# A change to a kernel

A Trainium2 kernel in raw Bass. Each change is traced through the code before it is run; then its result is given, and at the end why.

## The inputs

From the reference program:

~~~python
D_MODEL = 1024
BATCH = 1
SEQ = 256
DEPTH = 1
A_HEADS = 8
A_KV_HEADS = 2
A_HEAD_DIM = 64
IDX_HEADS = 8
IDX_DIM = 64
TOPK_MAX = 256
B_HEADS = 8
B_HEAD_DIM = 64
A_WIDTH = A_HEADS * A_HEAD_DIM
B_WIDTH = B_HEADS * B_HEAD_DIM
MIX_WIDTH = A_WIDTH + B_WIDTH
A_KV_WIDTH = A_KV_HEADS * A_HEAD_DIM
IDX_Q_WIDTH = IDX_HEADS * IDX_DIM
IN_SPLITS = (A_WIDTH, A_KV_WIDTH, A_KV_WIDTH, IDX_Q_WIDTH, IDX_DIM, IDX_HEADS,
             B_WIDTH, B_WIDTH, B_WIDTH, B_HEADS)
IN_COLS = sum(IN_SPLITS)
Q_BLOCK = 128
N_GROUPS = 4
EXPERTS_PER_GROUP = 8
N_EXPERTS = N_GROUPS * EXPERTS_PER_GROUP
TOPK_EXPERT = 2
D_FF_EXPERT = D_MODEL // 4
N_MOD = 6
EPS = 1e-6
HG_HEADS = 4
HG_KDIM = 128
HG_VDIM = 128
HG_WIDTH = HG_HEADS * HG_KDIM
CHUNK = 32
LRU_WIDTH = 512
LRU_BLOCKS = 8
LRU_BLOCK_DIM = LRU_WIDTH // LRU_BLOCKS
CONV_WIDTH = 4
LRU_C = 8.0
D_MIX = HG_WIDTH + LRU_WIDTH
D_IN = 4 * HG_WIDTH + 2 * LRU_WIDTH
D_FF = -(-8 * D_MODEL // (3 * 256)) * 256
def setup_inputs(seed=0):
    out = dict(first_inputs(seed))
    for name, value in second_inputs(seed + 1).items():
        if name != "x":
            out[name + "_2"] = value
    return out
def setup_inputs(seed=0):
    import zlib
    import numpy as np
    out = dict(_drawn_inputs(seed))
    spreads = {}
    factors = {'g_mix': 2.753,
     'g_out_a': 8.0,
     'g_out_b': 8.0,
     'g_ffn': 7.174,
     'b_group': 8.0,
     'b_router': 8.0,
     'g_final': 15.637,
     'mix_norm_w_2': 3.579,
     'hg_norm_w_2': 24.143,
     'lru_ba_2': 55.975,
     'lru_bx_2': 40.81,
     'ffn_norm_w_2': 13.013,
     'final_norm_w_2': 7.468,
     'conv_b_2': 5.985}
    for name, (base, spread) in spreads.items():
        noise = np.random.default_rng([zlib.crc32(name.encode()), seed]).standard_normal(out[name].shape)
        drawn = base * np.exp(spread * noise) if base else spread * noise
        out[name] = __import__('jax').numpy.asarray(drawn.astype(out[name].dtype))
    for name, factor in factors.items():
        out[name] = (out[name] * factor).astype(out[name].dtype)
    return out
~~~

## The kernel

This version passes the check below. Parts that the changes do not touch are left out, as marked.

~~~python
from contextlib import ExitStack
import concourse.bass as bass
from concourse import mybir
F32 = mybir.dt.float32
I32 = mybir.dt.int32
U32 = mybir.dt.uint32
ALU = mybir.AluOpType
ACT = mybir.ActivationFunctionType
AX = mybir.AxisListType
ENG = mybir.EngineType
P = 128
L = 256
BLK = L // P
D = 1024
KT = D // P
# ... lines 16 to 19 left out
TOPK = min(256, L // 4)
IN_COLS = 2896
AQ, AK, AV, IQ, IK, IW, BQ, BK, BV, BF = 0, 512, 640, 768, 1280, 1344, 1352, 1864, 2376, 2888
GROUPS, PER_GROUP = 4, 8
EXPERTS = GROUPS * PER_GROUP
FE = 256
PAIRS = 2 * L
WIN = 64
WINDOWS = PAIRS // WIN
TEAMS = EXPERTS // 2
COLS = PAIRS + WIN
HG = 4
CHUNK = 32
CHUNKS = L // CHUNK
CONV = 4
LRU_C = 8.0
D_FF = 2816
FT = D_FF // P
TAKEN = -3.4e38
NEG = -1.0e30
BIG = 3.0e38
SLOTS = 4
SLOT_F = KT * 776
ADA_FIRST = 2 * D
ADA_HALF = D
ADA_AT = [2048, 2816, 3584, 4352, 5120, 5888, 6144]
ADA_N = len(ADA_AT) - 1
PE_K = 5
Q = 32
IN_WIDTH = (584, 520, 512, 512, 768)
IN_UNITS = (5, 9, 13, 17, 23)
FFN_STEP = 3
FFN_N = -(-FT // FFN_STEP)
DOWN_STEP = 6
DOWN_N = -(-FT // DOWN_STEP)
HOMES = SLOTS + 2
LATE = ([("expert", e, 4 if e % HOMES == HOMES - 1 else 2) for e in range(EXPERTS)]
        + [("in2", c, 2) for c in range(4)]
        + [("out2", c, 1) for c in range(2)] + [("ffn", c, 2) for c in range(FFN_N)]
        + [("down", c, 1) for c in range(DOWN_N)])
NUMBER = {(kind, c): n for n, (kind, c, _) in enumerate(LATE)}
ADA0_OWN = ("scale 0", "scale 3", "scale 5", "scale 7", "shift 5")
XT_BANK = (2, 3, 1, 5)
STD = {"tok": 1, "b": 2, "a": 3, 3: 4, 2: 5, 4: 6, 6: 7}
SSQ = {"b": 1, "a": 2, 3: 3, 2: 4, 4: 5, 6: 6}
SUMS = {"b": 1, "a": 2, "g": 3, "x": 4, "ffn": 5, "out": 6}
SIGMOID = {"f": 1, "q": 2, "gelu": 3, "g": 4}
FOR_ACT = {"last_diff": 1, "half_power": 2, "gelu_in": 3}
SQUARED = {2: 0, 4: 2, 6: 4}
SCALED = {3: 0, 2: KT, 4: 2 * KT, 5: 3 * KT}
GROUP_COLS = 8
FIRST_TILES = 6
ROUTE_COLS = GROUP_COLS + EXPERTS
ORDER = ([("ada0", 0, 3, 0), ("ada0", 3, 2, 1), ("ada0", 7, 1, 2), ("in", 0, 1, 3), ("ada", 0, 1, 0), ("in", 1, 1, 1), ("in", 2, 2, 2), ("ada", 1, 1, 0), ("in", 3, 2, 3),
          ("ada", 2, 1, 1), ("ada", 3, 1, 0), ("in", 4, 1, 2), ("ada", 4, 1, 1), ("ada", 5, 1, 0),
          ("out", 0, 1, 1), ("out", 1, 1, 3)]
         + [(kind, c, dmas, n % HOMES if kind == "expert" else (n + 2) % SLOTS) for n, (kind, c, dmas) in enumerate(LATE)])
SLOT, ARRIVED = {}, {}
_counts = [0] * HOMES
for _kind, _c, _dmas, _slot in ORDER:
# ... lines 80 to 86 stand in the diff
for _rows, _list in ((PA_ROWS, [("c", 8), ("b_ada", 48), ("g_mix", 8), ("g_ffn", 8), ("g_final", 8)]),
                     (PB_ROWS, [("g_out_a", 4), ("g_out_b", 4), ("mix2", 8), ("ffn2", 8), ("final2", 8),
                                ("lb0", 4), ("lb1", 4), ("hg_norm", 1), ("conv_w", 16), ("conv_b", 4),
                                ("lru_ba", 4), ("lru_bx", 4), ("lru_a", 4)])):
    _at = 0
    for _name, _k in _list:
        _rows[_name] = (_at, _at + _k)
        _at += _k
PA_N = 80
N_CONST, N_PAR_A, N_PAR, N_WR = 11, 5, 16, 5
PB_N = 73
class Count:
    def __init__(self):
        self.n = 0
    def up(self, k=1):
        self.n += k
        return self.n
def build(nc, x, c, w_ada, b_ada, g_mix, w_in, b_forget, g_out_a, g_out_b, w_out, g_ffn, w_group,
          b_group, w_router, b_router, w_gate, w_up, w_down, g_final, mix_norm_w_2, w_in_2, hg_lb_2,
          hg_norm_w_2, conv_w_2, conv_b_2, lru_wa_2, lru_ba_2, lru_wx_2, lru_bx_2, lru_a_2, w_out_2,
          ffn_norm_w_2, w_gate_up_2, w_down_2, final_norm_w_2, out):
    with ExitStack() as ctx:
        def sb(name, shape, dt=F32):
            return ctx.enter_context(nc.sbuf_tensor(name, shape, dt))
        def sem(name):
            return ctx.enter_context(nc.semaphore(name))
        ring = sb("ring", [P, SLOTS, SLOT_F])
        xT = sb("xT", [P, KT, L])
        hs = sb("hs", [P, 2, KT, L])
        hT, sq = hs[:, 0], hs[:, 1]
        mixT = sb("mixT", [P, KT, L])
        tok = sb("tok", [P, BLK, D])
        ident = sb("ident", [P, P])
        ones = sb("ones", [P, P])
        tri = sb("tri", [P, L])
        parA = sb("parA", [P, PA_N])
        parB = sb("parB", [P, PB_N])
        mod = sb("mod", [P, 48])
        gains = sb("gains", [P, 2, KT])
        silu_c = sb("silu_c", [P, KT])
        rstd = sb("rstd", [P, 2, L])
        small = sb("small", [P, 64])
        arena = sb("arena", [P, 15760])
        wins_i = sb("wins_i", [1, WINDOWS, TEAMS], I32)
        flag_i = sb("flag_i", [1, 1], I32)
        idx_u = sb("idx_u", [P, 2, BLK, 8], U32)
        def cut(at, *shape):
            n = 1
            for s in shape:
                n *= s
            v = arena[:, at:at + n]
            if len(shape) == 2:
                v = v.rearrange("p (a b) -> p a b", b=shape[1])
            if len(shape) == 3:
                v = v.rearrange("p (a b c) -> p a b c", b=shape[1], c=shape[2])
            return v
        qA = cut(0, 4, L)
        qI = cut(1024, 4, L)
        qB = cut(2048, 4, L)
        kB = cut(3072, 4, L)
# ... lines 147 to 175 left out
        xw = cut(4608, 2 * KT, WIN).rearrange("p (u k) n -> p u k n", u=2)
# ... lines 177 to 183 left out
        put = cut(8192, 2 * BLK, 2, WIN).rearrange("p (u b) h r -> p u b h r", u=2)
        put_two = cut(14240, BLK, 2, WIN)
        own_rows = sb("own_rows", [P, WINDOWS, TEAMS])[:]
        turned = cut(10240, 2, 512)
        put_both = cut(8192, 2 * BLK, 3, WIN).rearrange("p (u b) h r -> p u b h r", u=2)
        act_turned = cut(10240, 2, FE)
        put_turned = ((cut(10752, L), cut(11008, L)), (cut(8960, L), cut(13312, L)))
        y_low = (cut(9216, 512), rstd[:].rearrange("p a t -> p (a t)"))
        y_high = (cut(9728, 512), cut(14752, 512))
# ... lines 193 to 273 left out
        team_n = piece(304, TEAMS)
        first_n = piece(320, TEAMS)
# ... lines 276 to 288 left out
        ps = ctx.enter_context(nc.psum_tensor("ps", [P, 8, 512], F32))
# ... lines 290 to 333 left out
        put_done, put_taken, last_halves = sem("put_done"), sem("put_taken"), sem("last_halves")
        w_y_done, w_comb_done = sem("w_y_done"), sem("w_comb_done")
        comb_done, comb_taken = sem("comb_done"), sem("comb_taken")
# ... lines 337 to 359 left out
        def ada_columns(c):
            n, m = ada_width(c) // P, ADA_AT[c] // P
            return slice(384 + 6 * c, 384 + 6 * c + n), slice(m, m + n)
# ... lines 363 to 377 left out
        def _(sp):
# ... lines 379 to 481 left out
            for team in range(HOMES // 2, TEAMS):
                sp.wait_ge(gate_up_used, team - HOMES // 2 + 1)
                if team == TEAMS - 1:
# ... lines 485 to 530 left out
        def _(pool):
# ... lines 532 to 590 left out
            for g, w in enumerate((lru_wa_2, lru_wx_2)):
                for odd in range(2):
                    q = slice(64 * odd, 64 * odd + 64)
# ... lines 594 to 596 left out
        def _(pe):
# ... lines 598 to 614 left out
            def quarters(bank, lhsT, rhs, first=False, last=False):
                n = rhs.shape[1] // 4
                for g in range(4):
                    mm = pe.matmul(ps[Q * g:Q * g + Q, bank, 0:n], lhsT=lhsT, rhs=rhs[:, n * g:n * g + n], start=first,
                                   stop=last, skip_group_check=True)
# ... lines 620 to 720 left out
            def dots(j, done):
                if done:
                    pe.wait_ge(dots_taken, 2 * done)
                for qb, keys, o in ((slice(0, P), slice(0, P), slice(0, P)), (slice(P, L), slice(0, L), slice(P, NK))):
                    for half in range(2):
                        q = slice(64 * half, 64 * half + 64)
# ... lines 727 to 766 left out
            for q in (slice(0, HEADS), slice(64, 64 + HEADS)):
# ... lines 768 to 771 left out
            def pair(p, half):
                q = slice(64 * half, 64 * half + 64)
# ... lines 774 to 778 left out
            def logits_of(p):
# ... lines 780 to 783 left out
                for o, qb, keys in ((slice(0, P), 0, slice(0, P)), (slice(P, NK), 1, slice(0, L))):
# ... lines 785 to 788 left out
                    if p < 4:
                        for half in range(2):
                            q = slice(64 * half, 64 * half + 64)
# ... lines 792 to 802 left out
            def values(p):
# ... lines 804 to 806 left out
                for b, o in ((0, slice(0, L)), (1, slice(P, L))):
# ... lines 808 to 870 left out
            def out_b(m):
                w = weights("out", m // 4, KT, 512)
                for k in range(4, KT):
                    last = pe.matmul(ps[:, m // 2, (m % 2) * L:(m % 2 + 1) * L], lhsT=w[:, k, (m % 4) * P:(m % 4 + 1) * P],
                                     rhs=mixT[:, k, :], start=m % 2 == 0 and k == 4, stop=k == KT - 1,
                                     skip_group_check=True)
                if m % 2:
                    last.then_inc(ob_done, 1)
            def out_a(m):
                w = weights("out", m // 4, KT, 512)
                for k in range(4):
                    last = pe.matmul(ps[:, 4 + m // 2, (m % 2) * L:(m % 2 + 1) * L],
                                     lhsT=w[:, k, (m % 4) * P:(m % 4 + 1) * P], rhs=mixT[:, k, :],
                                     start=m % 2 == 0 and k == 0, stop=k == 3, skip_group_check=True)
# ... lines 885 to 901 left out
            def out_part(kind, ch, half, tiles, last_of=None):
                w = weights(kind, ch, KT, 512)
                for m in tiles:
                    o = ps[:, m // 2, (m % 2) * L:(m % 2 + 1) * L]
                    for k in range(4 * half, 4 * half + 4):
                        last = pe.matmul(o, lhsT=w[:, k, (m % 4) * P:(m % 4 + 1) * P], rhs=mixT[:, k, :],
                                         start=last_of is None and m % 2 == 0 and k % 4 == 0,
                                         stop=last_of is not None and k % 4 == 3, skip_group_check=True)
                    if last_of is not None:
                        last.then_inc(mo_done, 1)
                        if m == tiles[-1]:
                            pe.wait_ge(mo_done, last_of)
                            pe.sem_inc(chunk_used, 1)
# ... lines 915 to 957 left out
            pe.matmul(ps[:, 7, 0:64], lhsT=strict[:], rhs=chosen, start=True, stop=False, skip_group_check=True)
            pe.matmul(ps[:, 7, 32:96], lhsT=ones[:], rhs=first, start=False, stop=False, skip_group_check=True)
            pe.matmul(ps[:, 7, 64:96], lhsT=ones[:], rhs=R_chosen[:, 1, :], start=False, stop=True,
                      skip_group_check=True).then_inc(rank_done, 1)
# ... lines 962 to 973 left out
            def gate_up(n, u, first=False, late=False):
                for k in range(KT):
# ... lines 976 to 979 left out
                    for h in range(2):
                        last = pe.matmul(ps[WIN * h:WIN * (h + 1), 0, :].rearrange("p (g n) -> p g n", g=2),
# ... lines 982 to 985 left out
                for b in range(BLK):
                    pe.transpose(ps[:, 1, FE + b * P:FE + (b + 1) * P], put[:, u, b].rearrange("p h r -> p (h r)"), ident[:])
                for f in range(2):
                    last = pe.transpose(ps[:, 1, f * P:(f + 1) * P], act_e[:, f * P:(f + 1) * P], ident[:])
                return last
            def down(n, u):
                for h in range(2):
                    pe.wait_ge(down_there[(2 * n + h) % HOMES], DOWN_THERE[2 * n + h])
                for k in range(2):
                    for h in range(2):
                        at = k * P + WIN * h
                        for half in range(2):
                            last = pe.matmul(ps[WIN * half:WIN * (half + 1), 2, :], lhsT=turned[:, u, at:at + WIN],
                                             rhs=expert_down(2 * n + h)[:, k, half * 512:(half + 1) * 512],
                                             start=k == 0 and h == 0, stop=k == 1 and h == 1)
                return last
            def combine(u, tiles):
                for j in tiles:
                    for half in range(2):
                        q, t = slice(WIN * half, WIN * (half + 1)), j + 4 * half
                        last = pe.matmul(ps[:, 4 + t // 2, (t % 2) * L:(t % 2 + 1) * L], lhsT=y_sb[q, j * P:(j + 1) * P],
                                         rhs=turned[q, u, FE:FE + L], start=False, stop=False, skip_group_check=True)
                return last
            def clear_banks():
                pe.wait_ge(gather_taken_a, 4)
                pe.wait_ge(gather_taken_v, 4)
                for j in range(4):
                    pe.matmul(ps[:, 4 + j, 0:8], lhsT=ones[:], rhs=turned[:, 1, 0:8], start=True, stop=False,
                              skip_group_check=True)
            def weights_there(n):
                for e in (2 * n, 2 * n + 1):
                    pe.wait_ge(arrived[e % HOMES], ARRIVED["expert", e])
            def last_halves_there():
                pe.wait_ge(last_halves, 64)
            def turn_act(n):
                for f in range(2):
                    last = pe.transpose(ps[:, 1, f * P:(f + 1) * P], act_e[:, f * P:(f + 1) * P], ident[:])
                last.then_inc(turn_done, 1)
            def turn_puts(m):
                for high in range(2):
                    for b in range(BLK):
                        last = pe.transpose(ps[:, 3, high * L + b * P:high * L + (b + 1) * P],
                                            put_both[:, m % 2, b, high:high + 2, :].rearrange("p h r -> p (h r)"), ident[:])
                last.then_inc(put_done, 1)
            def down_joined(n):
                u = n % 2
                for h in range(2):
                    pe.wait_ge(down_there[(2 * n + h) % HOMES], DOWN_THERE[2 * n + h])
                for h in range(2):
                    for k in range(2):
                        at = k * P + WIN * h
                        for half in range(2):
                            lo = (half ^ u) * 512
                            last = pe.matmul(ps[WIN * half:WIN * (half + 1), 2, :], lhsT=act_turned[:, u, at:at + WIN],
                                             rhs=expert_down(2 * n + h)[:, k, lo:lo + 512],
                                             start=k == 0 and h == 0, stop=k == 1 and h == 1)
                last.then_inc(chunk_used, 2)
            def combine_joined(m, tiles):
                for t in tiles:
                    y, p = (y_high if t // 4 else y_low)[m % 2], put_turned[m % 2][t // 4]
# ... lines 1046 to 1051 stand in the diff
                weights_there(n)
                gate_up(n, u, late=n == TEAMS - 1).then_inc(gu_done, 1)
                if u:
                    turn_puts(m)
                else:
                    pe.wait_ge(y_taken, 2 * n + 1)
                    pe.wait_ge(put_taken, m)
                    combine_joined(m - 1, JOINED[0:3])
                pe.wait_ge(act_ready, n + 2)
                turn_act(n)
                if n > 1:
                    combine_joined(m - 1, JOINED[5:8] if u else JOINED[3:5])
                pe.wait_ge(y_taken, 2 * n + 1)
                pe.wait_ge(turn_taken, n + 1)
                down_joined(n)
            def second_block():
                unit2 = Count()
                def bank2():
                    u = unit2.up() - 1
                    if u >= 8:
                        pe.wait_ge(u2_taken, u - 3)
                    elif u >= 4:
                        pe.wait_ge(u2_first, u - 3)
                    return ps[:, u % 4, :]
                def features2(ch, lo):
                    w = weights("in2", ch, KT, 768)
                    product(bank2()[:, 0:L], lambda k: w[:, k, lo:lo + P], lambda k: hT[:, k, :]).then_inc(u2_done, 1)
                def chunk2_used(units):
                    pe.wait_ge(u2_done, units)
                    pe.sem_inc(chunk_used, 1)
                chunk_there("in2", 0)
                w = weights("in2", 0, KT, 768)
                for i in range(4):
                    o = bank2()
                    for n, k in enumerate(JOINED):
                        if i == 0:
                            pe.wait_ge(raw_ready, n + 1)
                        last = pe.matmul(o[:, 0:L], lhsT=w[:, k, i * P:(i + 1) * P], rhs=h_raw[:, k, :], start=n == 0,
                                         stop=n == KT - 1)
                    last.then_inc(u2_done, 1)
                    if i == 1:
                        pe.wait_ge(sums_ready, SUMS["g"])
                        pe.wait_ge(comb_taken, KT)
                        pe.matmul(ps[:, 5, 0:L], lhsT=ones[:], rhs=sum_gsq, start=True, stop=True).then_inc(ssq_ready, 1)
                    if i == 2:
                        pe.wait_ge(sums_ready, SUMS["x"])
                        pe.matmul(ps[:, 6, 0:L], lhsT=ones[:], rhs=sum_sq, start=True, stop=True).then_inc(ssq_ready, 1)
                o = bank2()
                for k in range(KT):
                    pe.wait_ge(scaled, SCALED[3] + k + 1)
                    last = pe.matmul(o[:, 0:L], lhsT=w[:, k, 512:640], rhs=hT[:, k, :], start=k == 0, stop=k == KT - 1)
                last.then_inc(u2_done, 1)
                features2(0, 640)
                chunk2_used(6)
                chunk_there("in2", 1)
                features2(1, 0)
                features2(1, P)
                pe.wait_ge(std_ready, STD[2])
                pe.wait_ge(xc_ready, 4)
                pe.wait_ge(lru_there, 16 * 4)
# ... lines 1112 to 1131 left out
                for b in range(BLK):
                    t = slice(b * P, (b + 1) * P)
# ... lines 1134 to 1140 left out
                def chunk_states(chunks):
                    for ch in chunks:
                        b, r = divmod(ch, P // CHUNK)
                        rows = slice(CHUNK * r, CHUNK * (r + 1))
                        if ch >= 4:
                            pe.wait_ge(state_ready, ch - 3)
                        for h in range(HG):
                            n = slice(h * P, (h + 1) * P)
# ... lines 1149 to 1163 left out
                for h in range(HG):
                    n = slice(h * P, (h + 1) * P)
                    o = ps[:, 4 + h // 2, (h % 2) * L:(h % 2 + 1) * L]
                    for b in range(BLK):
                        pe.matmul(o[:, b * P:(b + 1) * P], lhsT=v_[:, b, n], rhs=sc_[:, b, h, :],
                                  start=h % 2 == 0 and b == 0, stop=False, skip_group_check=True)
                    for ch in range(1, CHUNKS):
                        t = slice(ch * CHUNK, (ch + 1) * CHUNK)
                        last = pe.matmul(o[:, t], lhsT=state(ch)[:, n], rhs=raw_q[:, h, t], start=False,
                                         stop=ch == CHUNKS - 1, skip_group_check=True)
# ... lines 1174 to 1191 left out
                for t in range(FT):
# ... lines 1193 to 1206 left out
                            last = pe.matmul(ps[:, t % 4, half * L:(half + 1) * L], lhsT=w[:, k, at:at + P],
                                             rhs=hT[:, k, :], start=k == 0, stop=k == KT - 1)
                    last.then_inc(ffn_done, 1)
                    if t == 1:
                        pe.wait_ge(sums_ready, SUMS["ffn"])
                        pe.matmul(ps[:, 6, 0:L], lhsT=ones[:], rhs=sq[:, 0, :], start=True, stop=True).then_inc(ssq_ready, 1)
                    if i == 0 and t:
                        pe.wait_ge(ffn_done, t)
                        pe.sem_inc(chunk_used, 1)
                    if t == FT - 1:
                        pe.wait_ge(ffn_done, FT)
                        pe.sem_inc(chunk_used, 1)
                def down_product(t, j, last=False):
                    ch, i = divmod(t, DOWN_STEP)
                    w = weights("down", ch, min(DOWN_STEP, FT - ch * DOWN_STEP), D)
                    return pe.matmul(ps[:, 4 + j // 2, (j % 2) * L:(j % 2 + 1) * L], lhsT=w[:, i, j * P:(j + 1) * P],
                                     rhs=ffn[:, t, :], start=t == 0 and j % 2 == 0, stop=t == FT - 1, skip_group_check=True)
                def turn_out(k):
                    pe.wait_ge(scaled, SCALED[5] + k + 1)
                    for b in range(BLK):
                        pe.transpose(ps[:, 2 * b + k // 4, (k % 4) * P:(k % 4 + 1) * P], hT[:, k, b * P:(b + 1) * P], ident[:])
                first_late = (DOWN_N - 1) * DOWN_STEP
                for t in range(first_late):
                    if t % DOWN_STEP == 0:
                        chunk_there("down", t // DOWN_STEP)
                    pe.wait_ge(ffn_taken, t + 1)
                    for j in range(KT):
                        last = down_product(t, j)
                    if t % DOWN_STEP == DOWN_STEP - 1:
                        last.then_inc(chunk_used, 1)
                chunk_there("down", DOWN_N - 1)
                pe.wait_ge(ffn_taken, FT)
                for i in range(4):
                    for t in range(first_late, FT):
                        for j in (2 * i, 2 * i + 1):
                            last = down_product(t, j)
                    last.then_inc(down_done, 1)
                    if i:
                        turn_out(2 * i - 2)
                        turn_out(2 * i - 1)
                turn_out(6)
                turn_out(7)
                pe.wait_ge(sums_ready, SUMS["out"])
                pe.wait_ge(sq_ready, SQUARED[6] + 4)
                for k in (0, 6, 7):
                    for b in range(BLK):
                        last = pe.matmul(ps[:, 4, b:b + 1], lhsT=sq[:, k, b * P:(b + 1) * P], rhs=ones[:, 0:1],
                                         start=k == 0 and b == 0, stop=k == KT - 1, skip_group_check=True)
                last.then_inc(ssq_ready, 1)
            pe.wait_ge(windows_ready, 2)
            pe.wait_ge(pad_ready, 5)
            too_many = pe.value_load(flag_i[0:1, 0:1], min_val=0, max_val=1)
            with pe.If(too_many < 1):
                gather()
                weights_there(0)
                gate_up(0, 0, first=True).then_inc(gu_done, 1)
                clear_banks()
                pe.wait_ge(act_ready, 2)
                turn_act(0)
                pe.wait_ge(turn_taken, 1)
# ... lines 1267 to 1276 stand in the diff
                clear_banks()
                for team in range(TEAMS):
                    weights_there(team)
                    if team == TEAMS - 1:
                        last_halves_there()
                    with pe.Fori(0, WINDOWS) as w:
                        n = w + team * WINDOWS
                        pe.wait_ge(windows_copied, n + 1)
                        gate_up(team, 0).then_inc(gu_done, 1)
                        pe.wait_ge(act_ready, n + 2)
                        turn(0).then_inc(turn_done, 1)
                        pe.wait_ge(turn_taken, n + 1)
                        down(team, 0).then_inc(w_y_done, 1)
                        pe.wait_ge(y_taken, n + 2)
                        combine(0, range(4)).then_inc(w_comb_done, 1)
# ... lines 1292 to 1298 stand in the diff
            def rows(tile, names, name):
                lo, hi = names[name]
                return hT[lo:hi, tile, 0:P]
            def rows_b(name):
                lo, hi = PB_ROWS[name]
                return mixT[lo:hi, 0, 0:P]
            for name, v in (("c", c[0]), ("b_ada", b_ada[0]), ("g_mix", g_mix[0]), ("g_ffn", g_ffn[0]),
                            ("g_final", g_final)):
                act.dma_start(rows(0, PA_ROWS, name), v.rearrange("(k p) -> k p", p=P)).then_inc(par_a_there, 16)
            def load_par_b(*names):
                for name, v in names:
                    act.dma_start(rows_b(name), v.rearrange("(k p) -> k p", p=P)).then_inc(par_there, 16)
            def std_of(i, n, bank=6, parts=1):
                act.wait_ge(ssq_ready, SSQ[i])
                act.activation(rstd[:].rearrange("p a t -> p (a t)")[:, 0:parts * L], ps[:, bank, 0:parts * L],
                               ACT.Sqrt, scale=1.0 / n, bias=EPS).then_inc(std_ready, 1)
            act.wait_ge(x_there, 16)
            for b in range(BLK):
                act.activation(xn[:, b, :], tok[:, b, :], ACT.Square, accum_out=tok_ssq[:, b:b + 1]).then_inc(act_step, 1)
            act.wait_ge(par_taken, 1)
            act.activation(silu_c[:], parA[:, 0:KT], ACT.Silu).then_inc(silu_c_ready, 1)
            act.wait_ge(act_step, BLK)
            act.activation(tok_std, tok_ssq, ACT.Sqrt, scale=1.0 / D, bias=EPS).then_inc(std_ready, 1)
            act.wait_ge(tok_rstd_ready, 1)
            for b in range(BLK):
                act.activation(xn[:, b, :], tok[:, b, :], ACT.Copy, scale=tok_std[:, b:b + 1]).then_inc(xn_ready, 1)
            for q in range(3):
                act.wait_ge(xT_tr, q + 1)
                act.activation(xT[:, 2 * q:2 * q + 2, :], ps[:, XT_BANK[q], :].rearrange("p (k t) -> p k t", k=2),
                               ACT.Copy).then_inc(xT_ready, 1)
            for bank in range(2):
                act.wait_ge(ada_rows_done, bank + 1)
                act.activation(row0[:, bank, :], ps[:, bank, 0:256], ACT.Copy).then_inc(row_taken, 1)
            act.wait_ge(mod_ready, 2)
            for k in (0, 1, 4, 5):
                act.activation(hT[:, k, :], ps[:, 4 + k // 2, (k % 2) * L:(k % 2 + 1) * L], ACT.Identity, bias=mod[:, k:k + 1],
                               scale=gains[:, 0, k:k + 1]).then_inc(h0_a, 1)
            load_par_b(("g_out_a", g_out_a[0]), ("g_out_b", g_out_b[0]), ("mix2", mix_norm_w_2[0]),
                       ("ffn2", ffn_norm_w_2[0]), ("final2", final_norm_w_2))
            act.dma_start(brow[0:1, 0:8], b_forget).then_inc(par_there, 16)
            unit = Count()
            def take(dst, src, scale=1.0):
                u = unit.up() - 1
                act.wait_ge(tile_ready, u + 1)
                act.activation(dst, src(ps[:, u % 2, :]), ACT.Copy, scale=scale).then_inc(tile_taken, 1)
            def whole(o):
                return o[:, 0:L]
            def relu_dots(j, done):
                act.wait_ge(dots_ready, done + 1)
                for half in range(2):
                    if done:
                        act.wait_ge(score_raw, 2 * (2 * (done - 1) + half + 1))
                    act.activation(relu[:, half, :], ps[:, 2 + half, 0:NK], ACT.Relu).then_inc(dots_taken, 1)
            def take_row(c):
                act.wait_ge(ada_rows_done, c + 3)
                act.activation(row[:, 0:ada_width(c) // 4], ps[:, 7, 0:ada_width(c) // 4], ACT.Copy).then_inc(row_taken, 1)
            take(kI[0:72, :], lambda o: o[0:72, 0:L])
            act.wait_ge(tile_taken, 1)
            act.dma_start(kI_up[64:128, :], kI[0:64, :]).then_inc(k_moved, 16)
            load_par_b(("lb0", hg_lb_2[0]), ("lb1", hg_lb_2[1]), ("hg_norm", hg_norm_w_2[0]))
# ... lines 1359 to 1485 left out
            def team_act(n, u, fast):
                act.wait_ge(gu_done, n + 1)
                if fast:
                    act.sem_inc(gate_up_used, 1)
# ... lines 1490 to 1497 left out
                if u:
                    act.wait_ge(put_done, m + 1)
                    for high in range(2):
                        last = act.activation(put_turned[m % 2][high], ps[:, 3, high * L:(high + 1) * L], ACT.Copy)
                    last.then_inc(put_taken, 1)
                act.wait_ge(chunk_used, 2 * n + 2)
                act.activation((y_low if u else y_high)[m % 2][WIN:P], ps[WIN:P, 2, :], ACT.Copy).then_inc(y_taken, 1)
            def second_block():
                for n, k in enumerate(JOINED):
                    act.wait_ge(comb_taken, n + 1)
                    act.activation(h_raw[:, k, :], xT[:, k, :], ACT.Copy, scale=gains[:, 0, k:k + 1]).then_inc(raw_ready, 1)
                for half in range(2):
                    tiles = slice(4 * half, 4 * half + 4)
# ... lines 1511 to 1515 left out
                act.sem_inc(u2_taken, 4)
# ... lines 1517 to 1587 left out
                for half in range(2):
                    tiles = slice(4 * half, 4 * half + 4)
# ... lines 1590 to 1604 left out
            with act.If(too_many < 1):
                take_gathered()
                for n in range(TEAMS):
                    team_act(n, n % 2, True)
                second_block()
            with act.Else():
                take_gathered()
                with act.Fori(0, TEAMS * WINDOWS) as i:
# ... lines 1613 to 1615 left out
        def _(ve):
# ... lines 1617 to 1633 left out
            for q in (slice(0, 64), slice(64, P)):
# ... lines 1635 to 1683 left out
            keys = (slice(0, P), slice(P, NK))
# ... lines 1685 to 1727 left out
            for q in (slice(0, HEADS), slice(64, 64 + HEADS)):
# ... lines 1729 to 1876 left out
            ve.tensor_scalar(flag_i[0:1, 0:1], most[0:1, :], float(WIN), None, ALU.is_gt).then_inc(windows_ready, 2)
# ... lines 1878 to 1896 left out
            for w in range(WINDOWS):
                ve.tensor_scalar(wins_i[0:1, w, :], starts_f[0:1, 0:EXPERTS:2], float(w * WIN), float(PAIRS), ALU.add, ALU.min
                                 ).then_inc(dve_step, 1)
            ve.wait_ge(pad_ready, 5)
            ve.tensor_tensor(rank[:, :, 0:EXPERTS].rearrange("p b (q h) -> p b q h", h=2),
                             place.rearrange("p b (q h) -> p b q h", h=2),
                             starts_f[:, 0:EXPERTS:2].unsqueeze(1).unsqueeze(3).broadcast_to([P, BLK, TEAMS, 2]),
# ... lines 1904 to 1907 left out
            ve.tensor_tensor(own_rows, first_n.unsqueeze(1).broadcast_to([P, WINDOWS, TEAMS]),
                             col_no[:, 0:PAIRS:WIN].unsqueeze(2).broadcast_to([P, WINDOWS, TEAMS]), ALU.subtract
                             ).then_inc(dve_step, 1)
            own()
            for q, op in ((slice(0, WIN), ALU.is_gt), (slice(WIN, P), ALU.is_le)):
                ve.tensor_scalar(own_rows[q], own_rows[q], row_no[q, :], None, op).then_inc(dve_step, 1)
            own(2)
            ve.wait_ge(top_exp, 1)
            ve.scalar_tensor_tensor(w_top[:, 0, :], e_diff, 1.0, g_sum, ALU.add, ALU.mult).then_inc(dve_step, 1)
            own()
            ve.reciprocal(w_top[:, 0, :], w_top[:, 0, :]).then_inc(dve_step, 1)
            own()
            ve.tensor_tensor(w_top[:, 1, :], w_top[:, 0, :], e_diff, ALU.mult).then_inc(dve_step, 1)
            own()
            ve.tensor_scalar(w_all[:, :, 0:EXPERTS], R_one[:, 0, :].rearrange("p (b e) -> p b e", b=BLK), 0.0, None,
                             ALU.mult).then_inc(dve_step, 1)
            own()
            for ch in range(2):
                for b in range(BLK):
                    ve.scalar_tensor_tensor(w_all[:, b, 0:EXPERTS], R_one[:, ch, b * EXPERTS:(b + 1) * EXPERTS],
                                            w_top[:, ch, b:b + 1], w_all[:, b, 0:EXPERTS], ALU.mult, ALU.add
                                            ).then_inc(dve_step, 1)
                own(2)
            pair_shape = [P, BLK, 2, WIN]
            def rows_equal(n, rows):
                return ve.tensor_tensor(put_two, rows.unsqueeze(1).unsqueeze(1).broadcast_to(pair_shape),
                                        rank[:, :, 2 * n:2 * n + 2].unsqueeze(3).broadcast_to(pair_shape), ALU.is_equal)
            def rows_weighted(n):
                return ve.tensor_tensor(put_two, put_two,
                                        w_all[:, :, 2 * n:2 * n + 2].unsqueeze(3).broadcast_to(pair_shape), ALU.mult)
            def rows_added(u):
                return ve.tensor_tensor(put[:, u], put_two[:, :, 0, :].unsqueeze(2).broadcast_to(pair_shape),
                                        put_two[:, :, 1, :].unsqueeze(2).broadcast_to(pair_shape), ALU.add)
            def put_rows_joined(n):
                rows_equal(n, col_no[:, 0:WIN]).then_inc(dve_step, 1)
                own()
                rows_weighted(n).then_inc(dve_step, 1)
                own()
                mine = put_both[:, n // 2 % 2]
                if n % 2:
                    return ve.tensor_tensor(mine[:, :, 1, :], put_two[:, :, 0, :], put_two[:, :, 1, :], ALU.add)
                return ve.tensor_tensor(mine[:, :, 0:3:2, :], put_two[:, :, 0, :].unsqueeze(2).broadcast_to(pair_shape),
                                        put_two[:, :, 1, :].unsqueeze(2).broadcast_to(pair_shape), ALU.add)
            def copy_window(u, at, tiles=slice(0, KT)):
                return ve.tensor_copy(xw[:, u, tiles, :], xsT[:, tiles, bass.ds(at, WIN)])
            def result():
                ve.tensor_copy(y_sb, ps[:, 2, :]).then_inc(y_taken, 1)
            def load(lo, n):
                return nc.values_load_multi_w_load_instructions(
                    wins_i[:].rearrange("o w e -> o (w e)")[0:1, bass.ds(lo, n)], engines=(ENG.DVE,), min_val=0,
                    max_val=PAIRS)[1]
            put_rows_joined(0).then_inc(dve_step, 1)
            too_many = ve.value_load(flag_i[0:1, 0:1], min_val=0, max_val=1)
            starts = load(0, 2)
            own()
            ve.wait_ge(windows_ready, 2)
            ve.wait_ge(pad_ready, 5)
            ve.sem_inc(y_taken, 1)
            ve.sem_inc(act_ready, 1)
            def take_gathered(tiles):
                for j in tiles:
                    ve.wait_ge(gather_done, j + 2)
                    ve.tensor_scalar(xsT[:, j, 0:PAIRS], ps[:, j, :], shift_q[:, j:j + 1], None, ALU.add
                                     ).then_inc(gather_taken_v, 1)
                ve.wait_ge(gather_taken_v, (tiles[-1] + 1) // 2)
                ve.wait_ge(gather_taken_a, (tiles[-1] + 1) // 2)
# ... lines 1974 to 1980 stand in the diff
                    if k % 4 == 0:
                        ve.wait_ge(sq_ready, SQUARED[2] + k // 4 + 1)
                    if k == 0:
                        ve.tensor_scalar(sum_gsq, sq[:, 0, :], gsq[:, 0:1], None, ALU.mult).then_inc(dve_step, 1)
                        own()
                    elif k < KT - 1:
                        ve.scalar_tensor_tensor(sum_gsq, sq[:, k, :], gsq[:, k:k + 1], sum_gsq, ALU.mult, ALU.add
                                                ).then_inc(dve_step, 1)
                        own()
                    else:
                        ve.scalar_tensor_tensor(sum_gsq, sq[:, k, :], gsq[:, k:k + 1], sum_gsq, ALU.mult, ALU.add
                                                ).then_inc(sums_ready, 1)
                for n in (4, 2):
                    ve.tensor_tensor(sq[:, 0:n, :], sq[:, 0:n, :], sq[:, n:2 * n, :], ALU.add).then_inc(dve_step, 1)
                    own()
                ve.tensor_tensor(sum_sq, sq[:, 0, :], sq[:, 1, :], ALU.add).then_inc(sums_ready, 1)
                ve.wait_ge(std_ready, STD[3])
                ve.reciprocal(rstd[:, 1, :], rstd[:, 1, :]).then_inc(dve_step, 1)
                own()
                for k in range(KT):
                    ve.scalar_tensor_tensor(hT[:, k, :], xT[:, k, :], gains[:, 0, k:k + 1], rstd[:, 1, :],
                                            ALU.mult, ALU.mult).then_inc(scaled, 1)
                ve.memset(lx[:, :, 1:4], 0.0).then_inc(dve_step, 1)
                for i in range(4):
                    ve.wait_ge(u2_done, i + 1)
                    ve.tensor_tensor(lx[:, i, 4:4 + L], ps[:, i, 0:L], rstd[:, 1, :], ALU.mult).then_inc(u2_first, 1)
                own()
                ve.wait_ge(u2_first, 4)
                cw, cb = PB_ROWS["conv_w"][0], PB_ROWS["conv_b"][0]
                for tap in range(CONV):
                    for j in range(4):
                        w_tap = parB[:, cw + 4 * tap + j:cw + 4 * tap + j + 1]
                        if tap == 0:
                            ve.tensor_scalar(xc[:, j, :], lx[:, j, 1:1 + L], w_tap, parB[:, cb + j:cb + j + 1], ALU.mult,
                                             ALU.add).then_inc(dve_step, 1)
                        else:
                            ve.scalar_tensor_tensor(xc[:, j, :], lx[:, j, 1 + tap:1 + tap + L], w_tap, xc[:, j, :],
                                                    ALU.mult, ALU.add
                                                    ).then_inc(xc_ready if tap == CONV - 1 else dve_step, 1)
                    if tap < CONV - 1:
                        own(4)
                ve.wait_ge(lru_par_a, 3)
                ve.tensor_tensor(m4, t8[:, 0:4], t8[:, 4:8], ALU.add).then_inc(dve_step, 1)
                ve.tensor_tensor(u4, u4, t4, ALU.add).then_inc(dve_step, 1)
                own(2)
                ve.reciprocal(m4, m4).then_inc(dve_step, 1)
                ve.tensor_scalar(lru_c, u4, LRU_C, None, ALU.mult).then_inc(dve_step, 1)
                ve.tensor_scalar(lru_nc, u4, -LRU_C, None, ALU.mult).then_inc(lru_par, 1)
                own(2)
                ve.tensor_tensor(lb, t8[:, 0:4], m4, ALU.mult).then_inc(dve_step, 1)
                own()
                ve.tensor_scalar(one_lb, lb, -1.0, 1.0, ALU.mult, ALU.add).then_inc(dve_step, 1)
                own()
                rstd_of(2)
                ve.wait_ge(scaled, SCALED[3] + KT)
                scale(2, xT, par(parA, PA_ROWS, "g_final"))
                ve.wait_ge(sigmoid_ready, SIGMOID["f"])
                for h in range(HG):
                    ve.tensor_scalar(f_[:, h, :], f_[:, h, :], one_lb[:, h:h + 1], lb[:, h:h + 1], ALU.mult, ALU.add
                                     ).then_inc(dve_step, 1)
# ... lines 2041 to 2081 left out
                for ch in range(CHUNKS - 1):
# ... lines 2083 to 2087 left out
                    for h in range(HG):
                        n = slice(h * P, (h + 1) * P)
# ... lines 2090 to 2108 left out
                for i in range(2):
                    h2 = slice(2 * i, 2 * i + 2)
# ... lines 2111 to 2161 left out
            with ve.If(too_many < 1):
                ve.sem_inc(windows_copied, 1)
                take_gathered((1, 3, 5))
                copy_window(0, starts[0], slice(0, FIRST_TILES)).then_inc(first_windows, 1)
                take_gathered((7,))
                copy_window(0, starts[0], slice(FIRST_TILES, KT)).then_inc(first_windows, 1)
                for n in range(TEAMS):
# ... lines 2169 to 2171 left out
                    if n + 1 < TEAMS:
# ... lines 2173 to 2177 left out
                    ve.tensor_copy((y_high if n % 2 else y_low)[n // 2 % 2][0:WIN], ps[0:WIN, 2, :]).then_inc(y_taken, 1)
                joined_steps = step.n
                second_block()
            with ve.Else():
                take_gathered((1, 3, 5, 7))
                for team in range(TEAMS):
                    with ve.Fori(0, WINDOWS) as w:
                        n = w + team * WINDOWS
                        copy_window(0, load(w * TEAMS + team, 1)[0])
                        rows_equal(team, col_no[:, bass.ds(w * WIN, WIN)]).then_inc(rows_found, 1)
# ... lines 2188 to 2192 left out
                        mine = own_rows.rearrange("p w q -> p (w q)")[:, bass.ds(w * TEAMS + team, 1)]
# ... lines 2194 to 2198 left out
                ve.sem_inc(dve_step, fast_steps)
# ... lines 2200 to 2220 left out
~~~

## The check

Each version is built for the chip and then run in the instruction-level simulator with its race detector on. The run must end, and the outputs must be finite and agree with the reference within bounds. A version can fail by a data race, a semaphore race, a deadlock, NaN or inf, wrong values, a read of memory that it has not written, or a refusal by the build. The simulator fills memory that was never written with NaN and refuses most reads of bytes that still belong to an earlier tile.

## Change 1, to the kernel above

~~~diff
--- before.py
+++ after.py
@@ -80,7 +80,7 @@
     _counts[_slot] += 16 * _dmas
     SLOT[_kind, _c], ARRIVED[_kind, _c] = _slot, _counts[_slot]
 DOWN_THERE = {e: 16 * (e // HOMES + 1) for e in range(EXPERTS)}
-JOINED = (0, 1, 4, 5, 2, 3, 6, 7)
+JOINED = (0, 4, 1, 5, 2, 6, 3, 7)
 LAST_IN = [max(e for e in range(EXPERTS) if e % HOMES == s) for s in range(SLOTS)]
 PA_ROWS = {}
 PB_ROWS = {}
@@ -1046,6 +1046,15 @@
                     last = pe.matmul(ps[:, 4 + t // 2, (t % 2) * L:(t % 2 + 1) * L], lhsT=y[:, (t % 4) * P:(t % 4 + 1) * P],
                                      rhs=p, start=False, stop=False, skip_group_check=True)
                 return last
+            def combine_halves(n, j):
+                m = n // 2 % 2
+                for half in range(2):
+                    q, high = slice(WIN * half, WIN * (half + 1)), half ^ (n % 2)
+                    t = j + 4 * high
+                    last = pe.matmul(ps[:, 4 + t // 2, (t % 2) * L:(t % 2 + 1) * L],
+                                     lhsT=(y_high if high else y_low)[m][q, j * P:(j + 1) * P],
+                                     rhs=put_turned[m][high][q], start=False, stop=False, skip_group_check=True)
+                return last
             def next_team(n):
                 u, m = n % 2, n // 2
                 pe.wait_ge(windows_copied, n + 1)
@@ -1267,10 +1276,14 @@
                 down_joined(0)
                 for n in range(1, TEAMS):
                     next_team(n)
+                pe.wait_ge(put_taken, TEAMS // 2)
+                for j in range(4):
+                    last = combine_halves(TEAMS - 2, j)
+                last.then_inc(w_comb_done, 1)
+                pe.wait_ge(w_comb_done, 1)
                 pe.wait_ge(y_taken, 2 * TEAMS + 1)
-                pe.wait_ge(put_taken, TEAMS // 2)
-                for half in range(2):
-                    combine_joined(TEAMS // 2 - 1, JOINED[4 * half:4 * half + 4]).then_inc(comb_done, 2)
+                for j in range(4):
+                    combine_halves(TEAMS - 1, j).then_inc(comb_done, 2)
                 second_block()
             with pe.Else():
                 gather()
@@ -1292,7 +1305,7 @@
                     pe.wait_ge(w_comb_done, (team + 1) * WINDOWS)
                     pe.sem_inc(gate_up_used, 1)
                     pe.sem_inc(chunk_used, 2)
-                pe.sem_inc(comb_done, 4)
+                pe.sem_inc(comb_done, KT)
                 second_block()
         @block.scalar
         def _(act):
@@ -1974,7 +1987,7 @@
             fast_steps = 2 * (TEAMS - 1)
             def second_block():
                 for n, j in enumerate(JOINED):
-                    ve.wait_ge(comb_done, n // 4 * 2 + 2)
+                    ve.wait_ge(comb_done, n // 2 * 2 + 2)
                     ve.scalar_tensor_tensor(xT[:, j, :], ps[:, 4 + j // 2, (j % 2) * L:(j % 2 + 1) * L], mod[:, 40 + j:41 + j], xT[:, j, :], ALU.mult,
                                             ALU.add).then_inc(comb_taken, 1)
                 for k in range(KT):
~~~

### Trace

1. The diff, hunk by hunk.
 - `JOINED` becomes (0, 4, 1, 5, 2, 6, 3, 7). It orders tiles in `combine_joined`, the DVE residual loop, the ACT `h_raw` loop and the first four in2 products.
 - New `combine_halves(n, j)`: two K=64 matmuls into PSUM banks 4 to 7, reading `y_low`/`y_high` and `put_turned`.
 - Fast tail: `put_taken` wait, team 14's halves, an increment of and wait on `w_comb_done`, `y_taken` wait, then team 15's halves with `comb_done` +2 per j.
 - Slow tail: `comb_done` rises by KT = 8 instead of 4.
 - DVE `second_block`: wait becomes `n // 2 * 2 + 2`.

2. `JOINED` inside `next_team`. An even n = 2m ≥ 2 runs `JOINED[0:3]` = 0, 4, 1 and `JOINED[3:5]` = 5, 2 for pair m-1; odd n runs `JOINED[5:8]` = 6, 3, 7. Every tile is combined once. n = 2 starts pair 0; n = 15 finishes pair 6 with tiles 6, 3, 7. These are K=128 matmuls, with no row tiling. Pair 7 is left to the tail, as before. Closed.

3. Does `combine_halves` pick the right y? For n = 14, m = 14//2%2 = 1. Half 0: q = 0:64, high = 0, t = j, from `y_low[1]`. Half 1: q = 64:128, high = 1, t = j+4, from `y_high[1]`. In `down_joined(14)`, u = 0, `lo = (half ^ u) * 512` puts columns 0:512 on partitions 0:64 and 512:1024 on 64:128. DVE copies 0:64 to `y_low[1]` and ACT copies 64:128 to `y_high[1]`. Match.
 For n = 15, u = 1: partitions 0:64 hold the high columns, copied by DVE to `y_high[1]`; 64:128 hold the low columns, copied by ACT to `y_low[1]`. The helper takes high = 1 for half 0 and high = 0 for half 1. Match.

4. Does `put_turned[m][high][q]` hold that team's rows? `put_rows_joined` writes slots 0 and 2 for an even team (`0:3:2`) and slot 1 for an odd one. `turn_puts` transposes `high:high + 2`. With high = 0, rows 0:64 are even and 64:128 odd; with high = 1, 0:64 are odd and 64:128 even. n = 14 reads (high 0, 0:64) and (high 1, 64:128), both even. n = 15 reads (high 1, 0:64) and (high 0, 64:128), both odd. The total equals the old K=128 sum.

5. Are the operands ready? For team 14's y: `y_taken` starts at 1 and gains 2 per team, so after teams 0 to 14 it is 31. `next_team(15)` waits for 2*15+1 = 31 before `down_joined(15)`, which precedes the tail. `put_taken` 8 comes from ACT after it copies `put_turned[1]` for m = 7. For team 15, `y_taken` 33 is awaited. Shapes are lhsT [64, 128], rhs [64, 256], both starting at partition 0 or both at 64; legal. Closed.

6. Do two row tiles meet in one bank within PE? Team 14: row tile 0 writes banks 4, 5 and row tile 64 writes banks 6, 7. Team 15: row tile 0 writes 6, 7 and row tile 64 writes 4, 5. Between the teams stands `last.then_inc(w_comb_done, 1)` and `pe.wait_ge(w_comb_done, 1)`. The Trainium skill's page on TensorE says matmuls complete in program order, so the last completion covers all eight. Within one team each bank has only one row tile. Closed. Only the taken branch increments `w_comb_done`, as far as the printed lines show.

7. Counts of `comb_done`. Fast: 2, 4, 6, 8 after j = 0, 1, 2, 3. DVE waits 2 for n = 0, 1 (tiles 0, 4), 4 for tiles 1, 5, 6 for tiles 2, 6, and 8 for tiles 3, 7. The increment sits on the second half, which completes after the first. Each tile's values are final when read. Slow: 8 at once, enough for the last wait. No deadlock and no stale value by address.

8. Is the bank free when DVE reads it? DVE reads `ps[:, 4 + j // 2, (j % 2) * L:(j % 2 + 1) * L]`.
 - After `comb_done` = 2, DVE reads tile 0: bank 4, columns 0:256, then tile 4: bank 6, columns 0:256.
 - PE meanwhile goes straight from `combine_halves(15, 0)` to `combine_halves(15, 1)`, with no wait between. Half 0 writes t = 5: bank 4 + 5//2 = 6, columns 256:512. Half 1 writes t = 1: bank 4, columns 256:512.
 Nothing orders these writes with the reads of tiles 0 and 4; all 128 partitions are on both sides, hence the same quadrants.
 In the old order, `comb_done` 2 followed tiles 0, 1, 4, 5, which finish banks 4 and 6, and PE then wrote only tiles 2, 3, 6, 7 in banks 5 and 7. The old wait therefore kept DVE and PE in separate banks.

9. Could a different wait save it? `comb_done` 2 is DVE's only gate at n = 0, and PE between j = 0 and j = 1 waits on nothing. The Trainium skill's page on PSUM says two engines in one bank and quadrant at once collide even at disjoint columns, and asks for guarding by bank and not by address. The same happens at j = 2 and 3: DVE reads tile 2 (bank 5) and tile 6 (bank 7) after 6, while PE writes tile 3 (bank 5) and tile 7 (bank 7). For j = 2 after `comb_done` 4, PE writes banks 5 and 7 while DVE reads tiles 1 and 5 in banks 4 and 6, which is clean. So two of the three overlaps conflict.

10. Remaining places. ACT waits `comb_taken` n+1 in `JOINED` order and PE multiplies in the same order with `raw_ready` n+1: consistent. The squares in `second_block` come after ACT has seen `comb_taken` 8. The bank 5 matmul waits `comb_taken` KT. ACT may now write `h_raw` tiles 2 and 6 while PE still reads y and `put_turned` for j = 3; the address of `h_raw` is left out, so nothing follows from it. Bank 2 is free for `bank2()` since `y_taken` 33 was awaited.

11. Weighing: the arithmetic, halves, counts and row-tile separation all hold. The fault met first is in the fast tail: DVE's read of tile 0 or 4 against PE's write of tile 1 or 5 in the same bank, unordered by any semaphore. The forecast is a PSUM bank conflict reported as a data race. The remaining doubt is whether the detector judges by bank or by bytes, since the bytes themselves are disjoint and final.

Verdict before the run: it fails with a data race (chance of passing: 30 in 100).

### Result

The version failed with a data race.

~~~text
PsumBankConflict: PSUM bank conflict (core 0): DVE READ(ps) and the earlier PE WRITE(ps) both use PSUM bank 4, partitions 0-31, and nothing orders them: the earlier instruction is PE instruction #1271 and engine DVE is only synchronized with PE instructions through #1269.
Prior Instruction I-1992 :  PE Matmult out=[dt.float32@ps_set+2304:[[4096, 128], [1, 256]]] in=[dt.float32@arena_set+1017600:[[15760, 64], [1, 256]], dt.float32@rstd_set+32896:[[512, 64], [1, 128]]] start_tensor_calc=False stop_tensor_calc=False tile_size=(64, 128) tile_position=(64, 0)  update:S[comb_done]+=2
Current Instruction I-6861 : DVE TensorScalarPtr wait:S[comb_done]>=2 out=[dt.float32@xT_set:[[2048, 128], [1, 256]]] in=[dt.float32@ps_set+2048:[[4096, 128], [1, 256]], dt.float32@mod_set+40:[[48, 128], [1, 1]], dt.float32@xT_set:[[2048, 128], [1, 256]]] op0=AluOpType.mult reverse0=False op1=AluOpType.add reverse1=False apply_transpose=False is_tensor_scalar_addr=False is_scalar_tensor_tensor=True is_tensor_tensor_scan=False negate_second_output=False  update:S[comb_taken]++1
~~~

## Trying a fix

Step 8 found this. PE #1271 is the second half at j = 1, writing tile 1 at `ps_set+2304` in bank 4; DVE, synchronized through #1269 by `comb_done` 2, reads tile 0 at `ps_set+2048`. The DVE wait must cover both tiles of each bank.

~~~diff
--- before.py
+++ after.py
@@ -1988,5 +1988,5 @@
             def second_block():
                 for n, j in enumerate(JOINED):
-                    ve.wait_ge(comb_done, n // 2 * 2 + 2)
+                    ve.wait_ge(comb_done, n // 4 * 4 + 4)
                     ve.scalar_tensor_tensor(xT[:, j, :], ps[:, 4 + j // 2, (j % 2) * L:(j % 2 + 1) * L], mod[:, 40 + j:41 + j], xT[:, j, :], ALU.mult,
                                             ALU.add).then_inc(comb_taken, 1)
~~~

DVE now waits for 4 before tiles 0, 4, 1, 5, when banks 4 and 6 are final and PE has only banks 5 and 7 left, and for 8 before the rest. This also closes the overlap at j = 3. The fast tail reaches exactly 8 and the slow branch gives 8 at once, so no wait starves. ACT again releases only four `h_raw` tiles early, the same set as originally. Some doubt remains over faults in left-out lines that the first one hid. Chance of passing: 90 in 100.

The patched version passed the check.

The run confirms that gating DVE at 4 and then 8 clears the message; the patched version was not run on a chip. The patch cures the fault: banks 4 and 6 are finished before the first read, banks 5 and 7 before the last four. It gives up the per-`j` handover: no DVE wait asks for 2 or 6 any more. The new `JOINED` order and team 14's early halves stay.

## Why change 1 failed

The rule is on the Trainium skill's PSUM page: two engines may not use one bank and quadrant unordered, even at disjoint columns. Before the change, the first signal followed a `JOINED` group of four tiles that filled two whole banks, so PE had none of them left to write. A chip can be harmed too, when the two accesses overlap in time: the page measures a TensorE write against a VectorE read as `PSUM_COLLISION`, mostly with wrong data for the reader.

The trace in hindsight. Step 8 decided it: it named the pair of instructions that the message reports. Step 9 correctly found the gate too weak and a second conflict at j = 3 in banks 5 and 7. No run shows that one alone; the patched version removes it as well, since its second wait is for 8. The failing run settles step 11's doubt: the detector judges by bank and partitions, since the two column ranges are disjoint. Step 10 left the address of `h_raw` open because its line is left out. The patched version again lets ACT write only four `h_raw` tiles before PE finishes j = 3, so the result does not settle what the finer signal would have risked there.

To carry over. When a change makes a PSUM handover signal finer, map each signal to the banks that are finished by then, and check that the producer's next writes do not return, with nothing ordering them against the reads, to a bank and quadrant that the reader has been let into, even at other columns.
